# A change to a kernel

A Trainium2 kernel in raw Bass. Each change is traced through the code before it is run; then its result is given, and at the end why.

## The inputs

From the reference program:

~~~python
D_MODEL = 1024
BATCH = 1
SEQ = 128
DEPTH = 2
DEC_BATCH = 1
DEC_SEQ = 512
PAST_LEN = 128
GRID_W = 64
MIX_WIDTH = D_MODEL
A_WIDTH = MIX_WIDTH // 2
B_WIDTH = MIX_WIDTH - A_WIDTH
DK = 128
DV = 128
H_A = A_WIDTH // DV
N_DIR = 2
CHUNK = 64
N_POOL_GROUPS = 4
POOL_GROUP = D_MODEL // N_POOL_GROUPS
POOL_WINDOWS = (2, 4, 8, 16)
D_FF = 2816
N_MOD = 6
N_EVEN = (DEPTH + 1) // 2
N_ODD = DEPTH // 2
EPS = 1e-6
DT_MIN = 0.001
DT_MAX = 0.1
QKV_END = 3 * A_WIDTH
GATE_END = QKV_END + A_WIDTH
BETA_END = GATE_END + N_DIR * H_A
ALPHA_END = BETA_END + N_DIR * H_A
BG_END = ALPHA_END + B_WIDTH
CG_END = BG_END + B_WIDTH
IN_AB = CG_END + B_WIDTH
kernel_name = "hybrid_deltanet_shortconv_pool_diffusion_step"
_drawn_inputs = setup_inputs
def setup_inputs(seed: int = 0) -> dict:
    key = jax.random.key(seed)
    ks = jax.random.split(key, 24)
    f32 = jnp.float32
    def nrm(k, shape, s):
        return jax.random.normal(k, shape, f32) * s
    dt = jnp.exp(jax.random.uniform(ks[9], (N_EVEN, N_DIR, H_A), f32)
                 * (math.log(DT_MAX) - math.log(DT_MIN)) + math.log(DT_MIN))
    dt_bias = dt + jnp.log(-jnp.expm1(-dt))
    a_log = jnp.log(jax.random.uniform(ks[10], (N_EVEN, N_DIR, H_A), f32, 1.0, 16.0))
    return {
        "x_prompt": nrm(ks[0], (BATCH, SEQ, D_MODEL), 1.0),
        "x_sample": nrm(ks[1], (DEC_BATCH, DEC_SEQ, D_MODEL), 1.0),
        "state_delta": nrm(ks[2], (DEC_BATCH, N_EVEN, N_DIR, H_A, DK, DV), 0.05),
        "c": nrm(ks[3], (DEC_BATCH, D_MODEL), 1.0),
        "c_ctx": nrm(ks[4], (D_MODEL,), 1.0),
        "norm_mix_g": 1.0 + nrm(ks[5], (DEPTH, D_MODEL), 0.05),
        "norm_ffn_g": 1.0 + nrm(ks[6], (DEPTH, D_MODEL), 0.05),
        "w_ada": nrm(ks[7], (DEPTH, D_MODEL, N_MOD * D_MODEL), 0.5 * D_MODEL ** -0.5),
        "b_ada": nrm(ks[8], (DEPTH, N_MOD * D_MODEL), 0.02),
        "w_in_ab": nrm(ks[11], (N_EVEN, D_MODEL, IN_AB), D_MODEL ** -0.5),
        "conv_qkv": nrm(ks[12], (N_EVEN, 3, QKV_END), 3 ** -0.5),
        "a_log": a_log,
        "dt_bias": dt_bias,
        "o_norm_g": 1.0 + nrm(ks[13], (N_EVEN, DV), 0.05),
        "conv_b": nrm(ks[14], (N_EVEN, 3, B_WIDTH), 3 ** -0.5),
        "w_out_ab": nrm(ks[15], (N_EVEN, MIX_WIDTH, D_MODEL), MIX_WIDTH ** -0.5),
        "w_pool": nrm(ks[16], (N_ODD, N_POOL_GROUPS, POOL_GROUP, POOL_GROUP), POOL_GROUP ** -0.5),
        "pool_scale": 1.0 + nrm(ks[17], (N_ODD, D_MODEL), 0.1),
        "w_ffn_gate": nrm(ks[18], (DEPTH, D_MODEL, D_FF), D_MODEL ** -0.5),
        "w_ffn_up": nrm(ks[19], (DEPTH, D_MODEL, D_FF), D_MODEL ** -0.5),
        "ffn_conv": nrm(ks[20], (DEPTH, 3, D_FF), 3 ** -0.5),
        "w_ffn_down": nrm(ks[21], (DEPTH, D_FF, D_MODEL), D_FF ** -0.5),
        "final_norm_g": 1.0 + nrm(ks[22], (D_MODEL,), 0.05),
    }
def setup_inputs(seed=0):
    import zlib
    import numpy as np
    out = dict(_drawn_inputs(seed))
    spreads = {}
    factors = {'state_delta': 5.135, 'norm_ffn_g': 2.958, 'o_norm_g': 7.749, 'pool_scale': 4.495}
    for name, (base, spread) in spreads.items():
        noise = np.random.default_rng([zlib.crc32(name.encode()), seed]).standard_normal(out[name].shape)
        drawn = base * np.exp(spread * noise) if base else spread * noise
        out[name] = jnp.asarray(drawn.astype(out[name].dtype))
    for name, factor in factors.items():
        out[name] = (out[name] * factor).astype(out[name].dtype)
    return out
~~~

## The kernel

This version passes the check below. Parts that the changes do not touch are left out, as marked.

~~~python
from contextlib import ExitStack
import numpy as np
import concourse.bass as bass
from concourse import mybir
P = 128
D = 1024
KD = D // P
SEQ_S, SEQ_P = 512, 128
GRID_W = 64
ROWS = SEQ_S // GRID_W
S0 = 1
P0 = S0 + SEQ_S + 1
W = P0 + SEQ_P + 2
HALF = W // 2
RANGES = [(S0, SEQ_S, 0), (P0, SEQ_P, 1)]
NH, DK = 4, 128
NQKV, NGATE, NB = 12, 4, 4
D_FF = 2816
NF = D_FF // P
# ... lines 20 to 25 stand in the diff
NT = len(TILES)
LEVELS = 7
PADW = 8
# ... lines 29 to 35 stand in the diff
ALU = mybir.AluOpType
ACT = mybir.ActivationFunctionType
ds = bass.ds
# ... lines 39 to 47 left out
def plan():
    at = dict(u=0, A=PRIMED, B=PRIMED, C=PRIMED, f=0)
# ... lines 50 to 53 left out
    for layer in range(2):
# ... lines 55 to 68 left out
class Steps:
    def __init__(self, eng, sem):
        self.eng, self.sem, self.done, self.more = eng, sem, 0, 0
    def tick(self, ins):
# ... lines 73 to 79 stand in the diff
        assert self.done - self.start == self.per, (self.done - self.start, self.per)
        self.more = 0
        self.done = self.start + n * self.per
def build(nc, t):
    ctx = ExitStack()
    with ctx:
        def sb(name, shape, dt=F32):
            return ctx.enter_context(nc.sbuf_tensor(name, shape, dt))
        def sem(name):
            return ctx.enter_context(nc.semaphore(name))
        x = sb("x", [P, KD, W])
        raw = [sb(f"raw{s}", [P, SLOT]) for s in range(2)]
        whi = [sb(f"whi{s}", [P, SLOT], F32R) for s in range(2)]
        wlo = [sb(f"wlo{s}", [P, SLOT], F32R) for s in range(2)]
        ada_raw = [sb(f"ada_raw{s}", [P, SLOT]) for s in range(2)]
        cols = sb("cols", [P, NCOLS])
        const = sb("const", [P, 4, P])
        mod = sb("mod", [P, 2, 6, KD, 2])
        silu_c = sb("silu_c", [P, KD, 2])
        c_parts = sb("c_parts", [P, 2, KD, 4], F32R)
        warm = sb("warm", [P, 1])
# ... lines 101 to 103 left out
        bias = sb("bias", [P, 2])
# ... lines 105 to 107 left out
        ident, tri_u, tri_l, ones = (const[:, j, :] for j in range(4))
        eps_col, scale_col = bias[:, 0:1], bias[:, 1:2]
        work = sb("work", [P, 10, W])
# ... lines 111 to 116 stand in the diff
        flat = work[:, :, :].rearrange("p a b -> p (a b)")
        chain = [[flat[:, (2 * j + c) * 512:(2 * j + c + 1) * 512].rearrange("p (h e) -> p h e", h=NH)
                  for c in range(2)] for j in range(6)]
        dec, mt, tt, btx, bty, ys = chain
# ... lines 121 to 124 left out
        off_h = nc.sbuf_base
        size_h = 2 * KD * W * 4
        hhi = nc.alloc_sbuf_tensor_at("hhi", [P, KD, W], F32R, offset=off_h)
        hlo = nc.alloc_sbuf_tensor_at("hlo", [P, KD, W], F32R, offset=off_h + size_h // 2)
# ... lines 129 to 131 left out
        off_m = off_h + size_h
# ... lines 133 to 138 left out
        o3 = o2 + max(NT * 4096, 8 * W * 4)
        sgate = nc.alloc_sbuf_tensor_at("sgate", [P, NGATE, W], F32, offset=o3)
        yb = nc.alloc_sbuf_tensor_at("yb", [P, NB, W], F32, offset=o3 + NGATE * W * 4)
        o4 = o3 + (NGATE + NB) * W * 4
        lmask = nc.alloc_sbuf_tensor_at("lmask", [P, 2 * LEVELS, P], F16, offset=o4)
# ... lines 144 to 149 stand in the diff
        inv_at = off_m + 2 * KD * W * 4
# ... lines 151 to 157 stand in the diff
        bank = [ps[:, j, :].rearrange("p (h e) -> p h e", h=NH) for j in range(8)]
        def halves(ap):
# ... lines 160 to 171 left out
        g_o = col("o_norm")
# ... lines 173 to 180 left out
        s_const = sem("const_loaded")
# ... lines 182 to 186 left out
        s_ada = [sem(f"ada_loaded{s}") for s in range(4)]
# ... lines 188 to 190 left out
        s_unit = sem("units_multiplied")
        s_ev = {n: sem(f"pair{n}_read") for n in "ABC"}
        s_c_parts = sem("c_parts_ready")
        s_ada_hi = sem("ada_hi")
        s_ada_lo = sem("ada_lo")
        s_ada_pe = sem("ada_multiplied")
# ... lines 197 to 205 left out
        s_rstd = sem("rstd_ready")
        s_a = sem("normed_ready")
        s_aff = sem("modulated")
        s_hi = sem("h_hi_ready")
        s_h = sem("h_ready")
# ... lines 211 to 214 left out
        s_dve = sem("dve_steps")
# ... lines 216 to 218 left out
        s_fold = sem("scales_folded")
        s_lmask = sem("level_masks_loaded")
# ... lines 221 to 226 stand in the diff
        s_l2ln = sem("qk_logs")
        s_l2r = sem("qk_rsqrt")
        s_l2 = sem("qk_normed")
# ... lines 230 to 260 left out
        s_oT = sem("o_transposed")
        s_oy = sem("o_gated")
        s_yhi = sem("y_hi")
        s_yready = sem("y_ready")
# ... lines 265 to 273 left out
        done_order = [scan_tile(c, s) for c, s in done_visits]
        O_BANKS = (0, 1, 6, 7)
# ... lines 276 to 278 left out
        batches.append((ADA_LAST, 96 - ADA_LAST))
        batch_end = [sum(b) // 2 - 1 for b in batches]
        row_banks = [(4, 5)] + [(7, 7)] * (NT + 1)
        col_bank = [0] + [7] * (NT + 1)
        def batch_of(n):
# ... lines 284 to 289 stand in the diff
        @block.sync
        def _(sp):
            def load(u, s, src, n=SLOT):
                sp.wait_ge(s_split, u - 1)
                sp.dma_start(raw[s][:, 0:n], src).then_inc(s_raw[s], 16)
            def load_ada(n, s):
# ... lines 296 to 313 stand in the diff
                sp.dma_start(ada_raw[s][:], t["w_ada"][ADA_FIRST + s]).then_inc(s_ada[s], 16)
            sp.dma_start(lmask[:], t["lmask"]).then_inc(s_lmask, 16)
            with sp.Fori(1, 14) as i:
                for s in range(2):
                    load(i * 2 + s, s, t["w_in"][i * 2 + s])
            sp.wait_ge(s_split, 28)
            for s in range(2):
                sp.dma_start(raw[s][:], t["w_ada"][ADA_FIRST + 2 + s]).then_inc(s_ada[2 + s], 16)
# ... lines 322 to 324 left out
            sp.wait_ge(s_ada_lo, ADA_LAST)
            for c in range(2):
                sp.dma_start(ss[c], t["state"][:, c]).then_inc(s_state, 16)
# ... lines 328 to 330 left out
            for c in range(2):
                sp.wait_ge(s_st[c], NT)
                sp.dma_start(t["new_state"][:, c], sp_[c]).then_inc(s_nst, 16)
# ... lines 334 to 336 left out
            sp.wait_ge(s_nst, 32)
            for s in range(2):
                load_ada_direct(ADA_LAST + s, s)
            for layer in range(2):
                if layer == 1:
# ... lines 342 to 352 stand in the diff
                    with sp.Fori(1 if (layer, g) == (1, 0) else 0, nf) as i:
                        for s in range(2):
                            load(i * 2 + (u + s), s, t["w_gu"][i * 2 + (2 * f0 + s)])
                    if layer == 0 and g == 0:
                        sp.wait_ge(s_unit, SEG["up", 0, 0]["u"])
                        sp.dma_start(inv_n[:], t["inv_n"]).then_inc(s_inv, 16)
# ... lines 359 to 362 left out
            for k in range(KD):
                sp.wait_ge(s_ychunk, k + 1)
                for (c0, n, cd) in RANGES:
                    sp.dma_start(t["y"][:, k, SEQ_S * cd:SEQ_S * cd + n], yout[:, k, c0:c0 + n]).then_inc(s_out, 16)
            sp.wait_ge(s_out, 16 * 2 * KD)
            sp.wait_ge(s_nst, 32)
        @block.gpsimd
        def _(pool):
            def split(u, half_u, s, n=SLOT, guard=True):
                pool.wait_ge(s_raw[s], half_u * 16 + 16)
                if guard:
                    pool.wait_ge(s_unit, u - 1)
                pool.sem_inc(s_go, 1)
                nc.gpsimd.tensor_scalar(whi[s][:, 0:n], raw[s][:, 0:n], 1.0, 0.0,
                                        ALU.mult, ALU.add).then_inc(s_whi, 1)
                pool.wait_ge(s_whi, u + 1)
                nc.gpsimd.tensor_tensor(wlo[s][:, 0:n], raw[s][:, 0:n], whi[s][:, 0:n].bitcast(F32),
                                        ALU.subtract).then_inc(s_split, 1)
            def split_pairs(u, n_pairs, n=SLOT, first=0):
                with pool.Fori(first, n_pairs) as i:
# ... lines 383 to 391 stand in the diff
                split(s, 0, s, guard=False)
            split_pairs(0, 14, first=1)
            pool.wait_ge(s_lmask, 16)
            def level_blocks(n, lv):
                for c in range(2):
# ... lines 397 to 402 left out
                    nc.gpsimd.tensor_tensor(bt[c][(LEVELS * n + lv) % 2], mt[c], level_mask(c, lv),
                                            ALU.mult).then_inc(s_bt[c], 1)
            def mask_attention(n):
                pool.wait_ge(s_am, 2 * n + 2)
                for c in range(2):
                    a = attn[:, 2 * n + c]
                    nc.gpsimd.tensor_tensor(a, a, tri_mask(c), ALU.mult).then_inc(s_at[c], 1)
# ... lines 410 to 421 left out
            pool.wait_ge(s_ada_pe, ADA_LAST)
            for s in range(2):
                split(u + s, u // 2, s)
            for s in range(NT):
                for c in range(2):
# ... lines 427 to 433 left out
                    for h in range(NH):
                        j = tl * 8 + c * NH + h
                        last = nc.gpsimd.tensor_scalar(kg[c][:, h], ktok[:, tl, h], ekg[:, j:j + 1], 1.0,
                                                       ALU.mult, ALU.mult)
                    last.then_inc(s_kg[c], 1)
            split_pairs(u, 4, first=1)
# ... lines 440 to 445 stand in the diff
        @block.tensor
        def _(pe):
            def products(pr, s, tiles, hi, lo, ks, wait_k=None):
                last = None
                for j, (tile, k) in enumerate(zip(tiles, ks)):
# ... lines 451 to 460 left out
            def ada(n):
                b = batch_of(n)
                s = n % 2
                if n == batches[b][0] and b:
# ... lines 465 to 473 stand in the diff
            def ada_columns(g):
                b = batch_of(2 * g)
                pe.wait_ge(s_ada_cp, g + 1)
                for h in range(2):
                    at = ADA_COLS + 2 * (2 * g + h - batches[b][0])
                    last = nc.tensor.matmul(ps[:, col_bank[b], at:at + 2], ada_rows[:, h * P:(h + 1) * P],
                                            col("sel")[0:4], start=True, stop=True)
                last.then_inc(s_ada_t, 1)
# ... lines 482 to 491 stand in the diff
                pe.wait_ge(s_acc, 9 * (q + 1))
                if q:
                    pe.wait_ge(s_mod, (None, NT + 1, NT + 1, NT + 2, NT + 2)[q])
                for b in range(2):
# ... lines 496 to 501 stand in the diff
                if g:
# ... lines 503 to 510 stand in the diff
                products("AB"[s], s, range(KD), hhi, hlo, range(KD), wait_k).then_inc(s_unit, 1)
            with pe.Fori(0, NQKV // 2) as i:
                for s in range(2):
                    in_unit(i * 2 + s, i, s, (lambda j: pe.wait_ge(s_h, PRIMED + j + 1)) if s == 0 else None)
# ... lines 515 to 558 left out
            def prepare(n, p):
                c0 = TILES[n]
# ... lines 561 to 627 left out
            for s in range(NT):
                for c in range(2):
                    tl = scan_tile(c, s)
                    c0 = TILES[tl]
# ... lines 632 to 695 left out
            for layer in range(2):
# ... lines 697 to 712 left out
                for g, nf in enumerate(GROUPS):
                    b = SEG["up", layer, g]
                    hr = 8 if layer == 0 else 24
                    with pe.Fori(0, nf) as i:
                        for s in range(2):
                            pe.wait_ge(s_split, i * 2 + (b["u"] + s + 1))
                            pe.wait_ge(s_ev["AB"[s]], i + b["AB"[s]])
                            wait_k = (lambda j: pe.wait_ge(s_h, PRIMED + hr + j + 1)) if s == 0 and g == 0 else None
                            products("AB"[s], s, range(KD), hhi, hlo, range(KD), wait_k).then_inc(s_unit, 1)
# ... lines 722 to 725 left out
        def _(act):
            own = Steps(act, s_act)
            def rsqrt_of_sums(q):
                own.sync()
                own.tick(nc.scalar.activation(warm[:], eps_col, ACT.Ln))
                act.wait_ge(s_norm, q + 1)
                if q:
                    act.wait_ge(s_a, 8 * q)
                own.tick(nc.scalar.activation(halves(rstd), pair["X"], ACT.Ln, bias=eps_col, scale=1.0 / D))
# ... lines 735 to 756 stand in the diff
                        act.wait_ge(name_of[s], i * base[s][1] + (base[s][0] + 1))
                        act.wait_ge(s_acc, i * 2 + (9 * q + 1))
                        nc.scalar.activation(sq[s], x[:, i * 2 + s, :], ACT.Square).then_inc(s_sq, 1)
            def squares_after(q, seg):
# ... lines 761 to 775 stand in the diff
                    act.wait_ge(s_ada_t, g)
                nc.scalar.activation(ada_rows[:], ada_row(2 * g), ACT.Copy)\
                    .then_inc(s_ada_cp, 1)
# ... lines 779 to 792 stand in the diff
                for s in range(2):
                    act.wait_ge(s_unit, i * 2 + (s + 1))
                    act.wait_ge(s_conv, i * 2 + PRIMED)
                    nc.scalar.activation(halves(pad[s]), pair["AB"[s]], ACT.Copy).then_inc(s_ev["AB"[s]], 1)
                    act.wait_ge(s_conv, i * 2 + (PRIMED + s + 1))
                    nc.scalar.activation(qkv[:, i * 2 + s, :], cv[s], ACT.Silu).then_inc(s_silu, 1)
            with act.Fori(0, NGATE // 2) as i:
                for s in range(2):
                    act.wait_ge(s_unit, i * 2 + (NQKV + s + 1))
# ... lines 802 to 808 left out
            nc.scalar.activation(tiles(tmp_a), bav[:, :, 0:8], ACT.Exp, scale=-1.0).then_inc(s_ga, 1)
# ... lines 810 to 840 left out
            for u in range(8):
                act.wait_ge(s_l2ln, PRIMED + u + 1)
                nc.scalar.activation(lnn[:, u, :], lnn[:, u, :], ACT.Exp, scale=-0.5,
                                     bias=scale_col if u < 4 else 0.0).then_inc(s_l2r, 1)
# ... lines 845 to 887 left out
            for s in range(NT):
                for c in range(2):
# ... lines 890 to 893 left out
                    for h in range(NH):
                        j = tl * 8 + c * NH + h
                        last = nc.scalar.activation(to[c][:, h], bank[4 * c + 1][:, h], ACT.Copy,
                                                    scale=egc[:, j:j + 1])
                    last.then_inc(s_t[c], 1)
                for c in range(2):
                    tl = scan_tile(c, s)
                    act.wait_ge(s_tr3[c], s + 1)
                    for h in range(NH):
                        j = tl * 8 + c * NH + h
                        last = nc.scalar.activation(vn[c][:, h], bank[4 * c][:, h], ACT.Copy, scale=beta[:, j:j + 1])
                    last.then_inc(s_vn[c], 1)
# ... lines 906 to 911 stand in the diff
            own.sync()
            nc.scalar.activation(ssq[:, 1], ssq[:, 1], ACT.Exp, scale=-0.5).then_inc(s_orr, 1)
            for j in range(NB):
                nc.scalar.activation(hhi[:, 4 + j, :], yb[:, j, :], ACT.Copy).then_inc(s_yhi, 1)
# ... lines 916 to 922 stand in the diff
                if layer == 1:
                    rsqrt_of_sums(2)
                    def pool_modulate(k):
                        act.wait_ge(s_a, 16 + k + 1)
                        for (pc, c0, n, cd) in POOL_RANGES:
                            last = nc.scalar.activation(hp[:, k, pc:pc + n], pad[k % 2][:, c0:c0 + n], ACT.Identity,
                                                        bias=mod[:, 1, 0, k, cd:cd + 1],
                                                        scale=mod[:, 1, 1, k, cd:cd + 1])
                        last.then_inc(s_aff, 1)
# ... lines 932 to 937 left out
                    for k in range(KD):
                        if k + 1 < KD:
                            pool_modulate(k + 1)
                        act.wait_ge(s_mixed, k + 1)
                        nc.scalar.activation(hhi[:, k, :], h32[k % 2], ACT.Copy).then_inc(s_hi, 1)
# ... lines 943 to 961 left out
        def _(dve):
            own = Steps(dve, s_dve)
# ... lines 964 to 989 left out
            def add_batch(b):
# ... lines 991 to 993 left out
                else:
                    dve.wait_ge(s_ada_pe, first + n)
# ... lines 996 to 1003 left out
            def apply_norm(q, lo0):
                dve.wait_ge(s_rstd, q + 1)
                def normed(k, s, waited):
                    dve.wait_ge(s_aff, waited)
# ... lines 1008 to 1023 stand in the diff
                own.tick(nc.vector.scalar_tensor_tensor(out=dst[:, 1:W - 1], in0=src[:, 0:W - 2], scalar=taps[0],
                                                        in1=dst[:, 1:W - 1], op0=ALU.mult, op1=ALU.add))
                own.sync()
                nc.vector.scalar_tensor_tensor(out=dst[:, 1:W - 1], in0=src[:, 2:W], scalar=taps[2],
                                               in1=dst[:, 1:W - 1], op0=ALU.mult, op1=ALU.add)\
                    .then_inc(s_conv, 1)
            def zero_pads(bufs):
                for v in bufs:
                    for a, b in ((0, S0), (S0 + SEQ_S, P0), (P0 + SEQ_P, W)):
                        last = nc.vector.memset(v[:, a:b], 0.0)
                return last
            nc.vector.memset(eps_col, EPS).then_inc(s_fill, 1)
            nc.vector.memset(scale_col, -0.5 * float(np.log(DK))).then_inc(s_fill, 1)
            zero_pads(h32 + cv).then_inc(s_fill, 1)
# ... lines 1038 to 1043 left out
            nc.vector.tensor_tensor(c_parts[:, 0, :, 2:4], silu_c[:], c_parts[:, 0, :, 0:2].bitcast(F32),
                                    ALU.subtract).then_inc(s_c_parts, 1)
# ... lines 1046 to 1062 left out
            dve.wait_ge(s_cols, 16)
            own.tick(nc.vector.tensor_copy(wba_hi[:], w_ba))
            own.sync()
# ... lines 1066 to 1072 stand in the diff
            fold_scale(0, 0, g_mix).then_inc(s_fold, 1)
            apply_norm(0, 0)
            with dve.Fori(0, NQKV // 2) as i:
                own.enter(i, 4)
                for s in range(2):
                    dve.wait_ge(s_ev["AB"[s]], i + (PRIMED + 1))
                    dve.wait_ge(s_silu, i * 2 + PRIMED)
# ... lines 1080 to 1099 left out
            with dve.Fori(0, 2) as i:
                own.enter(i, 4)
                for s in range(2):
                    u0 = NQKV + NGATE + 3 * s
                    pc, ph = "AB"[s], "BA"[s]
# ... lines 1105 to 1180 left out
            for s in range(NT):
# ... lines 1182 to 1200 left out
                for c in range(2):
                    tl = scan_tile(c, s)
                    dve.wait_ge(s_t[c], s + 1)
                    if first_visit(c, s):
                        nc.vector.tensor_tensor(osum[:, tl], to[c], bank[4 * c + 3], ALU.add).then_inc(s_to[c], 1)
# ... lines 1206 to 1212 left out
            for n in range(NT):
                o = osum[:, done_order[n]]
                nc.vector.tensor_tensor(o, o, ssq[:, 1, n * NH:(n + 1) * NH].unsqueeze(2).to_broadcast([P, NH, P]),
                                        ALU.mult).then_inc(s_on, 1)
            for v in (hhi, hlo):
                for a, b in ((0, S0), (S0 + SEQ_S, P0), (P0 + SEQ_P, W)):
                    nc.vector.memset(v[:, 0:NH, a:b].bitcast(F32), 0.0)
            for j in range(NB):
# ... lines 1221 to 1235 stand in the diff
            def pooled(k):
                gi = k // 2
                win = 2 << gi
                src, m = hp[:, k, :], WP
                for lv in range(gi + 1):
                    m -= 1 << lv
                    dst = psum_w[:, lv % 2, :]
                    own.tick(nc.vector.tensor_tensor(dst[:, 0:m], src[:, 0:m], src[:, (1 << lv):(1 << lv) + m],
# ... lines 1244 to 1265 stand in the diff
                        nc.vector.memset(hp[:, :, a:a + PADW], 0.0)
                    dve.wait_ge(s_rstd, 3)
                    dve.wait_ge(s_inv, 16)
                    b = SEG["pool"]
                    def pool_update(m):
                        n = "CB"[m % 2]
                        if m % 4 < 3:
                            dve.wait_ge(s_pm, 3 * (m // 4) + m % 4 + 1)
                        else:
                            dve.wait_ge(s_unit, b["u"] + m // 4 + 1)
                        for bk, pc, ln, xc, cd in PIECES:
                            last = nc.vector.scalar_tensor_tensor(
                                out=x[:, m, xc:xc + ln], in0=pair[n][:, bk, pc:pc + ln],
                                scalar=mod[:, 1, 2, m, cd:cd + 1], in1=x[:, m, xc:xc + ln],
# ... lines 1280 to 1300 stand in the diff
                    dve.wait_ge(s_mod, NT + 2)
                    fold_scale(1, 1, g_ffn).then_inc(s_fold, 1)
# ... lines 1303 to 1307 left out
                for g, nf in enumerate(GROUPS):
                    b = SEG["up", layer, g]
                    u, f = b["u"], b["f"]
                    with dve.Fori(0, nf) as i:
                        own.enter(i, 2)
                        dve.wait_ge(s_ev["A"], i + (b["A"] + 1))
                        dve.wait_ge(s_silu, i + (PRIMED + NQKV + f))
                        conv(pad[0], cv[0], [tap_ffn[:, layer, j, ds(i + GROUP_AT[g], 1)] for j in range(3)])
                        dve.wait_ge(s_silu, i + (PRIMED + NQKV + f + 1))
                        dve.wait_ge(s_unit, i * 2 + (u + 2))
                        dve.wait_ge(s_hid_hi, i + (f + PRIMED))
                        nc.vector.tensor_tensor(halves(h32[0]), halves(cv[1]), pair["B"], ALU.mult)\
                            .then_inc(s_ev["B"], 1)
                        dve.wait_ge(s_hid_hi, i + (f + PRIMED + 1))
# ... lines 1322 to 1335 left out
def kernel(**inputs):
# ... lines 1337 to 1366 left out
    w_ada = np.concatenate([a["w_ada"][0], a["w_ada"][1]], axis=1)
# ... lines 1368 to 1388 left out
    for name, (at, n) in COLS.items():
# ... lines 1390 to 1411 left out
    for gi in range(4):
        w = 2 << gi
        for c0, n, _ in RANGES:
# ... lines 1415 to 1430 left out
~~~

## The check

Each version is built for the chip and then run in the instruction-level simulator with its race detector on. The run must end, and the outputs must be finite and agree with the reference within bounds. A version can fail by a data race, a semaphore race, a deadlock, NaN or inf, wrong values, a read of memory that it has not written, or a refusal by the build. The simulator fills memory that was never written with NaN and refuses most reads of bytes that still belong to an earlier tile.

## Change 1, to the kernel above

~~~diff
--- before.py
+++ after.py
@@ -20,6 +20,7 @@
 ADA_COLS = 2 * P
 ADA_FIRST = 16
 ADA_LAST = 80
+ADA_POOL = 7
 GROUPS = [8, 7, 7]
 EPS = 1e-6
 TILES = [S0 + P * t for t in range(SEQ_S // P)] + [P0]
@@ -29,7 +30,7 @@
 WP = PADW + SEQ_S + PADW + SEQ_P + PADW
 POOL_RANGES = [(PADW, S0, SEQ_S, 0), (PADW + SEQ_S + PADW, P0, SEQ_P, 1)]
 SLOT = KD * P
-PRIMED = 2
+PRIMED = 4
 F32 = mybir.dt.float32
 F32R = mybir.dt.float32r
 F16 = mybir.dt.float16
@@ -73,7 +74,8 @@
         ins.then_inc(self.sem, 1)
         self.done += 1
     def sync(self, back=0):
-        self.eng.wait_ge(self.sem, self.more + self.done - back)
+        if self.done:
+            self.eng.wait_ge(self.sem, self.more + self.done - back)
     def enter(self, i, per):
         self.start, self.per, self.more = self.done, per, i * per
     def leave(self, n):
@@ -111,6 +113,7 @@
         pad = [work[:, 0, :], work[:, 1, :]]
         cv = [work[:, 2, :], work[:, 3, :]]
         h32 = [work[:, 4, :], work[:, 5, :]]
+        hb = h32 + cv
         sq = [work[:, 6, :], work[:, 7, :]]
         acc = work[:, 8, :]
         rstd = work[:, 9, :]
@@ -144,6 +147,8 @@
         end_m = o4 + 2 * LEVELS * P * 2
         ada_first = nc.alloc_sbuf_tensor_at("ada_first", [P, ADA_FIRST, SLOT], F32, offset=off_m)
         pe_tab = nc.alloc_sbuf_tensor_at("pe_tab", [P, 4, ROWS + GRID_W], F32, offset=off_h)
+        more = [nc.alloc_sbuf_tensor_at(f"more{j}", [P, SLOT], F32R, offset=off_h + 2048 + j * SLOT * 4)
+                for j in range(4)]
         assert ADA_FIRST * SLOT * 4 <= o4 - off_m
         hidhi = nc.alloc_sbuf_tensor_at("hidhi", [P, KD, W], F32R, offset=off_m)
         hidlo = nc.alloc_sbuf_tensor_at("hidlo", [P, KD, W], F32R, offset=off_m + KD * W * 4)
@@ -151,7 +156,9 @@
         yout = nc.alloc_sbuf_tensor_at("yout", [P, KD, W], F32, offset=off_m)
         inv_n = nc.alloc_sbuf_tensor_at("inv_n", [P, 4, W], F32, offset=inv_at)
         hp = nc.alloc_sbuf_tensor_at("hp", [P, KD, WP], F32, offset=inv_at + 4 * W * 4)
-        psum_w = nc.alloc_sbuf_tensor_at("psum_w", [P, 3, WP], F32, offset=off_m)
+        psum_w = nc.alloc_sbuf_tensor_at("psum_w", [P, 4, WP], F32, offset=off_m)
+        ada_pool = nc.alloc_sbuf_tensor_at("ada_pool", [P, ADA_POOL, SLOT], F32, offset=off_m + 4 * WP * 4)
+        assert 4 * WP * 4 + ADA_POOL * SLOT * 4 <= 2 * KD * W * 4
         assert inv_at + 4 * W * 4 + KD * WP * 4 <= end_m and end_m <= nc.sbuf_usable_end, end_m
         ps = ctx.enter_context(nc.psum_tensor("ps", [P, 8, 512], F32))
         pair = {n: ps[:, 2 * j:2 * j + 2, 0:HALF] for j, n in enumerate("ABCX")}
@@ -221,6 +228,8 @@
         s_nst = sem("new_states_written")
         s_zero = sem("prompt_states_zero")
         s_pm = sem("pool_products")
+        s_mean = sem("pool_means")
+        s_ada_pool = sem("ada_pool_loaded")
         s_mixed = sem("pool_mixed")
         s_l2sq = sem("qk_squares")
         s_l2sum = sem("qk_square_sums")
@@ -284,6 +293,9 @@
             return next(b for b in range(len(batches)) if n < sum(batches[b]))
         def ada_row(n):
             return ps[0:4, row_banks[batch_of(n)][n // 2 % 2], 0:ADA_COLS]
+        def ada_split(n):
+            j = n % 4 if n < ADA_FIRST else n % 2
+            return (whi + more[0:2])[j], (wlo + more[2:4])[j]
         def ada_source(n):
             return ada_first[:, n, :] if n < ADA_FIRST else (ada_raw + raw)[n % 4][:]
         block = ctx.enter_context(nc.Block())
@@ -296,18 +308,18 @@
                 sp.wait_ge(s_ada_lo, n + (ADA_FIRST - 3))
                 sp.dma_start((ada_raw + raw)[s][:], t["w_ada"][n + ADA_FIRST]).then_inc(s_ada[s], 16)
             def load_ada_direct(n, s):
-                sp.wait_ge(s_ada_pe, n - 1)
+                sp.wait_ge(s_ada_pe, n - 1 if n > ADA_LAST + 3 + ADA_POOL else min(n - 1, ADA_LAST + 2))
                 sp.dma_start(ada_raw[s][:], t["w_ada"][n]).then_inc(s_ada[s], 16)
             for sm in (*s_ev.values(), s_conv, s_silu, s_aff, s_h, s_hid_hi, s_l2ln):
                 sp.sem_inc(sm, PRIMED)
             sp.dma_start(cols[:], t["cols"]).then_inc(s_cols, 16)
             sp.dma_start(pe_tab[:], t["pe"]).then_inc(s_pe, 16)
             sp.dma_start(x[:], t["x"]).then_inc(s_x, 16)
+            sp.dma_start(const[:], t["const"]).then_inc(s_const, 16)
             n = ADA_FIRST // 4
             for q in range(4):
                 sp.dma_start(ada_first[:, n * q:n * (q + 1), :],
                              t["w_ada"][n * q:n * (q + 1)].rearrange("u p f -> p u f")).then_inc(s_ada1[q], 16)
-            sp.dma_start(const[:], t["const"]).then_inc(s_const, 16)
             for s in range(2):
                 sp.dma_start(raw[s][:], t["w_in"][s]).then_inc(s_raw[s], 16)
             for s in range(2):
@@ -342,11 +354,14 @@
                     u = SEG["pool"]["u"]
                     for s in range(2):
                         load(u + s, s, t["w_pool"][s])
+                    n = ADA_LAST + 2
+                    sp.wait_ge(s_unit, u)
+                    sp.dma_start(ada_pool[:], t["w_ada"][n:n + ADA_POOL].rearrange("u p f -> p u f"))\
+                        .then_inc(s_ada_pool, 16)
                     for s in range(2):
                         load(u + 2 + s, s, t["w_gu"][2 * NF + s])
-                    with sp.Fori(ADA_LAST // 2 + 1, 96 // 2) as i:
-                        for s in range(2):
-                            load_ada_direct(i * 2 + s, s)
+                    for n in range(ADA_LAST + 2 + ADA_POOL, 96):
+                        load_ada_direct(n, n % 2)
                 for g, nf in enumerate(GROUPS):
                     u = SEG["up", layer, g]["u"]
                     f0 = layer * NF + GROUP_AT[g]
@@ -383,9 +398,9 @@
                     for s in range(2):
                         split(i * 2 + (u + s), i + u // 2, s, n)
             def ada_lo(n):
-                s = n % 2
                 pool.wait_ge(s_ada_hi, n + 1)
-                nc.gpsimd.tensor_tensor(wlo[s][:], ada_source(n), whi[s][:].bitcast(F32),
+                hi, lo = ada_split(n)
+                nc.gpsimd.tensor_tensor(lo[:], ada_source(n), hi[:].bitcast(F32),
                                         ALU.subtract).then_inc(s_ada_lo, 1)
             pool.wait_ge(s_ada_pe, ADA_FIRST)
             for s in range(2):
@@ -440,6 +455,28 @@
             for layer in range(2):
                 if layer == 1:
                     split_pairs(SEG["pool"]["u"], 1)
+                    def pool_normed(k):
+                        pool.wait_ge(s_aff, PRIMED + 16 + max(k - 1, 0))
+                        nc.gpsimd.tensor_tensor(pad[k % 2], x[:, k, :], rstd, ALU.mult).then_inc(s_a, 1)
+                    def pool_lo(k):
+                        pool.wait_ge(s_hi, 16 + k + 1)
+                        nc.gpsimd.tensor_tensor(hlo[:, k, :], h32[k % 2], hhi[:, k, :].bitcast(F32),
+                                                ALU.subtract).then_inc(s_h, 1)
+                    pool.wait_ge(s_rstd, 3)
+                    pool_normed(0)
+                    pool_normed(1)
+                    for k in range(KD):
+                        if k + 2 < KD:
+                            pool_normed(k + 2)
+                        pool.wait_ge(s_mean, k + 1)
+                        for pc, c0, n, _ in POOL_RANGES:
+                            last = nc.gpsimd.tensor_tensor(h32[k % 2][:, c0:c0 + n],
+                                                           psum_w[:, 2 + k % 2, c0:c0 + n],
+                                                           hp[:, k, pc:pc + n], ALU.subtract)
+                        last.then_inc(s_mixed, 1)
+                        if k:
+                            pool_lo(k - 1)
+                    pool_lo(KD - 1)
                 for g, nf in enumerate(GROUPS):
                     split_pairs(SEG["up", layer, g]["u"], nf)
                     split_pairs(SEG["down", layer, g]["u"], 4, nf * P)
@@ -465,9 +502,9 @@
                     pe.wait_ge(s_mod, b)
                 pe.wait_ge(s_ada_lo, n + 1)
                 for k in range(4):
-                    for q, w in enumerate((whi, wlo)):
+                    for q, w in enumerate(ada_split(n)):
                         last = nc.tensor.matmul(ada_row(n), c_parts[:, q, 4 * s + k, :],
-                                                w[s][:, k * ADA_COLS:(k + 1) * ADA_COLS],
+                                                w[:, k * ADA_COLS:(k + 1) * ADA_COLS],
                                                 start=(s == 0 and k == 0 and q == 0),
                                                 stop=(s == 1 and k == 3 and q == 1))
                 last.then_inc(s_ada_pe, 1)
@@ -482,10 +519,17 @@
             def ada_direct(n):
                 if n == ADA_LAST:
                     pe.wait_ge(s_mod, NT + 1)
-                pe.wait_ge(s_ada[n % 2], 16 * ((ADA_LAST - ADA_FIRST) // 4 + (n - ADA_LAST) // 2 + 1))
+                j = n - (ADA_LAST + 2)
+                if 0 <= j < ADA_POOL:
+                    pe.wait_ge(s_ada_pool, 16)
+                    src = ada_pool[:, j, :]
+                else:
+                    use = 0 if j < 0 else (j - ADA_POOL + 1 + n % 2) // 2
+                    pe.wait_ge(s_ada[n % 2], 16 * ((ADA_LAST - ADA_FIRST) // 4 + use + 1))
+                    src = ada_raw[n % 2][:]
                 for k in range(KD):
                     at = ADA_COLS + 2 * (n - ADA_LAST)
-                    last = nc.tensor.matmul(ps[:, 7, at:at + 2], ada_raw[n % 2][:, k * P:(k + 1) * P],
+                    last = nc.tensor.matmul(ps[:, 7, at:at + 2], src[:, k * P:(k + 1) * P],
                                             silu_c[:, k, :], start=(k == 0), stop=(k == KD - 1))
                 last.then_inc(s_ada_pe, 1)
             def norm_sums(q):
@@ -496,6 +540,8 @@
                     last = nc.tensor.matmul(pair["X"][:, b], ones, acc[:, b * HALF:(b + 1) * HALF],
                                             start=True, stop=True)
                 last.then_inc(s_norm, 1)
+            pe.wait_ge(s_const, 16)
+            norm_sums(0)
             pe.wait_ge(s_c_parts, 1)
             for g in range(ADA_FIRST // 2):
                 ada(2 * g)
@@ -503,8 +549,6 @@
                     ada_columns(g - 1)
                 ada(2 * g + 1)
             ada_columns(ADA_FIRST // 2 - 1)
-            pe.wait_ge(s_const, 16)
-            norm_sums(0)
             def in_unit(u, half_u, s, wait_k=None):
                 pe.wait_ge(s_split, u + 1)
                 pe.wait_ge(s_ev["AB"[s]], half_u + PRIMED)
@@ -735,22 +779,24 @@
                 own.sync()
                 nc.scalar.activation(rstd, rstd, ACT.Exp, scale=-0.5).then_inc(s_rstd, 1)
             def modulate(q, layer, part):
-                rsqrt_of_sums(q)
+                if q:
+                    rsqrt_of_sums(q)
                 aff = 8 * q + PRIMED
                 hi0 = (0, 8, None, 24)[q] + PRIMED
-                with act.Fori(0, 4) as i:
-                    for s in range(2):
-                        k = i * 2 + s
-                        act.wait_ge(s_a, i * 2 + (8 * q + s + 1))
-                        act.wait_ge(s_h, i * 2 + (hi0 + s - 1))
-                        for c0, n, cd in RANGES:
-                            last = nc.scalar.activation(h32[s][:, c0:c0 + n], pad[s][:, c0:c0 + n], ACT.Identity,
-                                                        bias=mod[:, layer, 3 * part, ds(k, 1), cd],
-                                                        scale=mod[:, layer, 3 * part + 1, ds(k, 1), cd])
-                        last.then_inc(s_aff, 1)
-                    for s in range(2):
-                        act.wait_ge(s_aff, i * 2 + (aff + s + 1))
-                        nc.scalar.activation(hhi[:, i * 2 + s, :], h32[s], ACT.Copy).then_inc(s_hi, 1)
+                with act.Fori(0, 2) as i:
+                    for p in (0, 2):
+                        for s in range(p, p + 2):
+                            act.wait_ge(s_a, i * 4 + (8 * q + s + 1))
+                            act.wait_ge(s_h, i * 4 + (hi0 + s - 3))
+                            for c0, n, cd in RANGES:
+                                last = nc.scalar.activation(hb[s][:, c0:c0 + n], pad[s % 2][:, c0:c0 + n],
+                                                            ACT.Identity,
+                                                            bias=mod[:, layer, 3 * part, ds(i * 4 + s, 1), cd],
+                                                            scale=mod[:, layer, 3 * part + 1, ds(i * 4 + s, 1), cd])
+                            last.then_inc(s_aff, 1)
+                        for s in range(p, p + 2):
+                            act.wait_ge(s_aff, i * 4 + (aff + s + 1))
+                            nc.scalar.activation(hhi[:, i * 4 + s, :], hb[s], ACT.Copy).then_inc(s_hi, 1)
             def squares(q, name_of, base):
                 with act.Fori(0, 4) as i:
                     for s in range(2):
@@ -761,15 +807,15 @@
                 b = SEG[seg]
                 squares(q, (s_ev["C"], s_ev["B"]), ((b["C"], 1), (b["B"], 1)))
             def ada_hi(n):
-                s = n % 2
                 if n < ADA_FIRST:
                     if n % 4 == 0:
                         act.wait_ge(s_ada1[n // 4], 16)
                 else:
                     act.wait_ge(s_ada[n % 4], 16 * ((n - ADA_FIRST) // 4 + 1))
-                if n >= 2:
-                    act.wait_ge(s_ada_pe, n - 1)
-                nc.scalar.activation(whi[s][:], ada_source(n), ACT.Copy).then_inc(s_ada_hi, 1)
+                back = 4 if n < ADA_FIRST else 2
+                if n >= back:
+                    act.wait_ge(s_ada_pe, n - back + 1)
+                nc.scalar.activation(ada_split(n)[0][:], ada_source(n), ACT.Copy).then_inc(s_ada_hi, 1)
             def ada_copy(g):
                 act.wait_ge(s_ada_pe, 2 * g + 2)
                 if g:
@@ -779,14 +825,15 @@
             act.wait_ge(s_cols, 16)
             nc.scalar.activation(silu_c[:], cond, ACT.Silu).then_inc(s_silu_c, 1)
             squares(0, (s_x0, s_x0), ((0, 2), (1, 2)))
-            ada_hi(0)
-            ada_hi(1)
+            for n in range(4):
+                ada_hi(n)
+                if n == 1:
+                    rsqrt_of_sums(0)
             for g in range(ADA_FIRST // 2):
-                if g + 1 < ADA_FIRST // 2:
-                    ada_hi(2 * g + 2)
                 ada_copy(g)
-                if g + 1 < ADA_FIRST // 2:
-                    ada_hi(2 * g + 3)
+                for n in (2 * g + 4, 2 * g + 5):
+                    if n < ADA_FIRST:
+                        ada_hi(n)
             act.wait_ge(s_fold, 1)
             modulate(0, 0, 0)
             with act.Fori(0, NQKV // 2) as i:
@@ -906,6 +953,8 @@
                 for n, (_, s_done) in enumerate(done_visits):
                     if s_done == s - 1:
                         o_squares(n)
+            own.sync()
+            own.tick(nc.scalar.activation(warm[:], eps_col, ACT.Ln))
             o_squares(NT - 1)
             own.sync()
             own.tick(nc.scalar.activation(ssq[:, 1], ssq[:, 0], ACT.Ln, bias=eps_col, scale=1.0 / DK))
@@ -916,7 +965,7 @@
             for n in range(NT):
                 act.wait_ge(s_oy, n + 1)
                 c0 = TILES[done_order[n]]
-                nc.scalar.activation(hhi[:, 0:NH, c0:c0 + P], chain[n % 2][0], ACT.Copy).then_inc(s_yhi, 1)
+                nc.scalar.activation(hhi[:, 0:NH, c0:c0 + P], chain[n % 3][0], ACT.Copy).then_inc(s_yhi, 1)
             squares_after(1, "out")
             modulate(1, 0, 1)
             for layer in range(2):
@@ -1008,16 +1057,14 @@
                     nc.vector.tensor_tensor(pad[s], x[:, k, :], rstd, ALU.mult).then_inc(s_a, 1)
                 def lo(k, s, waited):
                     dve.wait_ge(s_hi, waited)
-                    nc.vector.tensor_tensor(hlo[:, k, :], h32[s], hhi[:, k, :].bitcast(F32),
+                    nc.vector.tensor_tensor(hlo[:, k, :], hb[s], hhi[:, k, :].bitcast(F32),
                                             ALU.subtract).then_inc(s_h, 1)
                 for s in range(2):
                     normed(s, s, 8 * q + PRIMED)
-                with dve.Fori(0, KD // 2 - 1) as i:
-                    for s in range(2):
-                        normed(i * 2 + (s + 2), s, i * 2 + (8 * q + PRIMED + s + 1))
-                        lo(i * 2 + s, s, i * 2 + (lo0 + s + 1))
-                for k in range(KD - 2, KD):
-                    lo(k, k % 2, lo0 + k + 1)
+                for k in range(KD):
+                    if k + 2 < KD:
+                        normed(k + 2, k % 2, 8 * q + PRIMED + k + 1)
+                    lo(k, k % 4, lo0 + k + 1)
             def conv(src, dst, taps, per=2):
                 own.tick(nc.vector.tensor_scalar(dst[:, 1:W - 1], src[:, 1:W - 1], taps[1], None, ALU.mult))
                 own.sync()
@@ -1066,7 +1113,8 @@
             own.tick(nc.vector.tensor_tensor(wba_lo[:], w_ba, wba_hi[:].bitcast(F32), ALU.subtract))
             for n in range(ADA_FIRST):
                 dve.wait_ge(s_ada_hi, n + 1)
-                nc.vector.tensor_tensor(wlo[n % 2][:], ada_source(n), whi[n % 2][:].bitcast(F32),
+                hi, lo = ada_split(n)
+                nc.vector.tensor_tensor(lo[:], ada_source(n), hi[:].bitcast(F32),
                                         ALU.subtract).then_inc(s_ada_lo, 1)
             add_batch(0)
             dve.wait_ge(s_mod, 1)
@@ -1221,15 +1269,23 @@
                 dve.wait_ge(s_yhi, j + 1)
                 nc.vector.tensor_tensor(hlo[:, 4 + j, :], yb[:, j, :], hhi[:, 4 + j, :].bitcast(F32),
                                         ALU.subtract).then_inc(s_yready, 1)
+            def gated(n):
+                c0 = TILES[done_order[n]]
+                dve.wait_ge(s_oT, n + 1)
+                if n >= 3:
+                    dve.wait_ge(s_yready, NB + n - 2)
+                nc.vector.scalar_tensor_tensor(out=chain[n % 3][0], in0=bank[O_BANKS[n % 4]], scalar=g_o,
+                                               in1=sgate[:, :, c0:c0 + P], op0=ALU.mult, op1=ALU.mult)\
+                    .then_inc(s_oy, 1)
+            gated(0)
             for n in range(NT):
                 c0 = TILES[done_order[n]]
-                dve.wait_ge(s_oT, n + 1)
-                nc.vector.scalar_tensor_tensor(out=chain[n % 2][0], in0=bank[O_BANKS[n % 4]], scalar=g_o,
-                                               in1=sgate[:, :, c0:c0 + P], op0=ALU.mult, op1=ALU.mult)\
-                    .then_inc(s_oy, 1)
+                if n + 1 < NT:
+                    gated(n + 1)
                 dve.wait_ge(s_yhi, NB + n + 1)
-                nc.vector.tensor_tensor(hlo[:, 0:NH, c0:c0 + P], chain[n % 2][0],
+                nc.vector.tensor_tensor(hlo[:, 0:NH, c0:c0 + P], chain[n % 3][0],
                                         hhi[:, 0:NH, c0:c0 + P].bitcast(F32), ALU.subtract).then_inc(s_yready, 1)
+            dve.wait_ge(s_yready, NB + NT)
             zero_pads(h32 + cv).then_inc(s_fill, 1)
             update_x("out", 0, 0, q=1)
             apply_norm(1, 8)
@@ -1244,22 +1300,13 @@
                                                      ALU.add))
                     own.sync()
                     src = dst
+                if k >= 2:
+                    dve.wait_ge(s_mixed, k - 1)
                 for pc, c0, n, _ in POOL_RANGES:
-                    own.tick(nc.vector.tensor_tensor(psum_w[:, 2, c0:c0 + n], src[:, pc - win // 2:pc - win // 2 + n],
-                                                     inv_n[:, gi, c0:c0 + n], ALU.mult))
-                own.sync()
-                for pc, c0, n, _ in POOL_RANGES:
-                    last = nc.vector.tensor_tensor(h32[k % 2][:, c0:c0 + n], psum_w[:, 2, c0:c0 + n],
-                                                   hp[:, k, pc:pc + n], ALU.subtract)
-                last.then_inc(s_mixed, 1)
-            def pool_normed(k):
-                if k > 1:
-                    dve.wait_ge(s_aff, PRIMED + 16 + k - 1)
-                nc.vector.tensor_tensor(pad[k % 2], x[:, k, :], rstd, ALU.mult).then_inc(s_a, 1)
-            def pool_lo(k):
-                dve.wait_ge(s_hi, 16 + k + 1)
-                nc.vector.tensor_tensor(hlo[:, k, :], h32[k % 2], hhi[:, k, :].bitcast(F32),
-                                        ALU.subtract).then_inc(s_h, 1)
+                    last = nc.vector.tensor_tensor(psum_w[:, 2 + k % 2, c0:c0 + n],
+                                                   src[:, pc - win // 2:pc - win // 2 + n],
+                                                   inv_n[:, gi, c0:c0 + n], ALU.mult)
+                last.then_inc(s_mean, 1)
             for layer in range(2):
                 if layer == 1:
                     for a in (0, PADW + SEQ_S, WP - PADW):
@@ -1280,21 +1327,15 @@
                                 op0=ALU.mult, op1=ALU.add)
                         last.then_inc(s_ev[n], 1)
                     clear_acc(3)
-                    pool_normed(0)
                     for k in range(KD):
-                        if k + 1 < KD:
-                            pool_normed(k + 1)
                         dve.wait_ge(s_aff, PRIMED + 16 + k + 1)
                         pooled(k)
-                        if k:
-                            pool_lo(k - 1)
                         if k % 2 and k > 1:
                             pool_update(k - 3)
                             pool_update(k - 2)
                         if k % 2 == 0 and k > 2:
                             for s in range(2):
                                 add_squares(k // 2 - 2, 3, s)
-                    pool_lo(KD - 1)
                     for s in range(2):
                         add_squares(KD // 2 - 2, 3, s)
                     add_batch(NT + 1)
~~~

### Trace

1. The hunks in order.
- `ADA_POOL = 7`; `PRIMED` 2 to 4; `sync` skips when `done` is 0.
- `hb = h32 + cv`. New `more` (over `hhi`), a fourth `psum_w` row, `ada_pool`, `s_mean`, `s_ada_pool` and `ada_split`.
- Sync: `load_ada_direct` bound changed, const loaded earlier, `ada_pool` load.
- Pool: `ada_lo` by `ada_split`; takes over `pool_normed`, the mean subtraction and `pool_lo`.
- PE: `ada`, `ada_direct` sources; `norm_sums(0)` first.
- Act: `modulate` over four buffers, `ada_hi` depth 4, early `rsqrt_of_sums(0)`, extra warm Ln, `chain[n % 3]`.
- DVE: `apply_norm` unrolled with `hb`, `gated` one ahead, a wait before `zero_pads`, `pooled` ends in `s_mean`.

2. Priming. `sp.sem_inc(sm, PRIMED)` gives 4, and the printed waits use the name. For `modulate` at k = i*4+s, `s_h >= hi0 + k - 3` asks for lo(k-4). At q=0, k=0 it asks 1 of 4; k=4 asks 5, lo(0); k=7 asks 8, lo(3). Each is the last reader of `hb[k%4]`. It closes.

3. Can `pad` be overwritten early? `normed(k + 2, k % 2, 8 * q + PRIMED + k + 1)`: normed(2) asks 5 at q=0, modulate 0 complete; normed(7) asks 10, modulate 5 complete. Act's first pair needs only `s_a` 1 and 2, so no cycle arises.

4. Early ada. `more` spans off_h+2048 to off_h+18432, above the 1152-byte `pe_tab` and inside the 20608-byte `hhi`. n=4 reuses slot 0 after `s_ada_pe >= 1`; n=15 asks 12, meaning 11 finished. Act writes `hhi` only after `ada_copy(7)` waited for `s_ada_pe` 16. Pool's first weight split also waits for 16. This closes.

5. Early norm. `norm_sums(0)` waits const and `s_acc` 9 and writes X, banks 6 and 7. Batch 0 rows use banks 4 and 5, columns bank 0. The skipped first `own.sync()` has no earlier tick to cover.

6. Direct ada. n=80,81 have use 0. n=82..88 read `ada_pool`. n=89: j=7, use (0+1+1)//2 = 1; n=90: (1+1)//2 = 1; n=91: (2+2)//2 = 2; n=95: j=13, (6+2)//2 = 4. Loads 89 and 90 wait for 82; 91 waits for 90. `ada_pool` ends at 10624+28672 = 39296 of 41216 bytes. Its load waits for `s_unit >= u`, after all layer 0 down products. Slots and counts agree.

7. Gated chain. `gated(3)` waits `s_yready` 4+1, lo(0) complete; `gated(4)` waits 6. `chain[2][0]` is flat 2048..2560, inside cv[1] (1932..2576). The later `zero_pads` waits for NB+NT = 9, so pad columns are cleared after the last chain read. `s_oT` follows the scan's PE work. It closes.

8. Pool phase. GpSimd touches only SBUF here, legal by the Trainium skill's PSUM page. `pool_normed(2)` asks `s_aff` 21, modulate 0. Subtraction k asks `s_mean` k+1. DVE's write of `psum_w[2 + k%2]` asks `s_mixed` k-1, so subtraction k-2 is complete. `pool_lo(k-1)` waits `s_hi` 16+k, after which `h32` may be reused at k+1. No cycle: k+1 is modulated before the wait for mixed k. The level write of the next `pooled` follows a same-engine read of `psum_w`; VectorE is a strict FIFO per the Trainium skill's PSUM page, and the read comes first. The dependent levels keep `own.sync()`.

9. q=3 asks `s_h` 25, while the pool phase ends at 28. Could act write h32[1] before pool_lo(7)? `rsqrt_of_sums(3)` needs sums, x updates and pool products, and those products consume every `s_h`. The order is transitive.

10. What do the new `hb[2]`, `hb[3]` hold in columns that `modulate` does not write? It writes only `RANGES`: 1..512 and 514..641. Then `nc.scalar.activation(hhi[:, i * 4 + s, :], hb[s], ACT.Copy)` copies all 644 columns. Columns 0, 513, 642 and 643 therefore depend on earlier contents.

11. For q=0 and q=1, `zero_pads(h32 + cv)` runs before the norm, and no printed line dirties cv between. For q=3, layer 0's FFN stands between: `conv(pad[0], cv[0], ...)` writes `dst[:, 1:W - 1]`, columns 1..642. At 513 the value is tap1*src[513] + tap0*src[512] + tap2*src[514]. The last two sources are real tokens, so cv[0][513] is nonzero, and likewise cv[0][642] through src[641]. h32[0] escapes this: it is `halves(cv[1]) * pair["B"]`, and B is zero where the input padding is zero.

12. Does anything clear cv before q=3? The printed pool section clears `hp` pads only and writes h32 on ranges. Lines 1303 to 1307 are left out; step 8's schedule still owes the last two updates, the last squares and `apply_norm` there. No printed line clears cv.

13. Consequence. In layer 1, `hhi`/`hlo` rows 2 and 6 take cv[0], with stale convolution data at 513 and 642; rows 3 and 7 take cv[1]. PE multiplies all columns into pair A, act copies to `pad[0]`, and `conv` reads `src[:, 2:W]` and `src[:, 0:W - 2]`. Column 512 takes tap2*src[513], column 514 takes tap0*src[513], column 641 takes tap2*src[642]. The last sample token and both end tokens of the prompt get gate inputs from garbage of ordinary size. The values are finite and were written, so neither NaN nor an unwritten read appears.

14. Ranking. The stale padding of step 11 holds on every schedule and ends in wrong boundary tokens of layer 1's FFN. The ordering questions close by their waits. The remaining doubts are whether an unprinted line clears cv and whether the bound tolerates three bad tokens. The forecast is wrong values.

Verdict before the run: it gives wrong values (chance of passing: 21 in 100).

### Result

The version failed with a data race.

~~~text
RaceCondition: Single-core race (core 0)
READ(hp_71) without proper synchronization with prior op WRITE(hp_71) which is DVE instruction #786, but this READ is only synchronized with DVE instructions through #785.
Prior Instruction I-9718 : DVE Memset out=[dt.float32@hp_71_set:[[5312, 128], [664, 8], [1, 8]]] mode=Const constant=0 
Current Instruction I-9726 : DVE TensorTensor wait:S[modulated]>=21 out=[dt.float32@psum_w_72_set:[[2656, 128], [1, 663]]] in=[dt.float32@hp_71_set:[[5312, 128], [1, 663]], dt.float32@hp_71_set+1:[[5312, 128], [1, 663]]] op=AluOpType.add  update:S[dve_steps]++1
  Fi
~~~

## Trying a fix

DVE instruction #786 is the memset of `hp[:, :, 0:8]`; #785 is the last DVE instruction covered by wait `modulated` >= 21. The reader is `pooled(0)`'s first add, over columns 0 to 663. Previously `pool_normed(0)` on DVE followed the memsets, and its `s_a` led through modulation to that wait. Moving it to GpSimd cut this; step 8 trusted queue order. A counted DVE instruction after the memsets must be awaited; `own` supplies it. Two reuses lost their waits likewise: `pooled(k+1)` may overwrite the level row read by mean k, and subtraction k overwrites `h32` read by `pool_lo(k-2)`; `s_mean` and `s_h` order them. Steps 11-13's stale `cv` padding needs clearing, so that clear carries the tick.

~~~diff
--- before.py
+++ after.py
@@ -470,4 +470,6 @@
                             pool_normed(k + 2)
                         pool.wait_ge(s_mean, k + 1)
+                        if k > 1:
+                            pool.wait_ge(s_h, PRIMED + 16 + k - 1)
                         for pc, c0, n, _ in POOL_RANGES:
                             last = nc.gpsimd.tensor_tensor(h32[k % 2][:, c0:c0 + n],
@@ -1294,4 +1296,6 @@
                 win = 2 << gi
                 src, m = hp[:, k, :], WP
+                if k:
+                    dve.wait_ge(s_mean, k)
                 for lv in range(gi + 1):
                     m -= 1 << lv
@@ -1314,4 +1318,6 @@
                     dve.wait_ge(s_rstd, 3)
                     dve.wait_ge(s_inv, 16)
+                    own.tick(zero_pads(cv))
+                    own.sync()
                     b = SEG["pool"]
                     def pool_update(m):
~~~

The tick follows all three `hp` memsets on DVE, so its wait covers them before any level. `s_mean` >= k and `s_h` >= 19 + k count only earlier instructions of the waiting engine, so neither adds a cycle. The `cv` clear comes after `s_rstd` 3, likely past every layer 0 reader, and keeps the boundary tokens right. Unprinted lines may hide another order that `s_a` from DVE had supplied, such as the modulation columns; a pass is likelier than not. Chance of passing: 72 in 100.

The patched version passed the check.

The run confirms that the patched lines pass together, though not on a chip; the `s_mean` wait, the `s_h` wait and the `cv` clear were not tested alone. The tick and `own.sync()` cure the reported pair with a completion wait. "step 8 trusted queue order" fits only `psum_w`; that step does not treat the `hp` memsets. "count only earlier instructions of the waiting engine" holds for `s_mean`, but 20 of the counts in `s_h` are Sync's priming and DVE's `apply_norm`; all of these come before the pool phase, so that wait still adds no cycle. The forecast's "likely" and its remark on modulation columns rest on left-out lines.

## Why change 1 failed

The rule is the checker's, in its message: program order on DVE alone does not order a read after a write, so a wait or an explicit drain must cover the write's completion. The Trainium skill's VectorE page states a like hazard. Before the change, Act's `s_aff` followed a wait on DVE's `s_a`, and so covered the unmarked memsets.

On a chip the named pair is probably harmless: the same page measured that one intervening DVE op removes the stale read, and three more memsets stand between. Not run.

The trace in hindsight. The forecast was right that the version fails, but named another fault than the one reported. Step 8 followed `pool_normed` only on its new engine and never listed what its removal took from DVE. Step 12 quoted nothing of the `hp` memsets beyond "clears `hp` pads only", and step 14 declared "The ordering questions close by their waits". The printed memset without `then_inc`, beside the removed `.then_inc(s_a, 1)`, showed the gap.

Step 8 also closed the `psum_w` reuse with "strict FIFO". `pooled(0)` reads `psum_w[:, 0]` in its mean and `pooled(1)` rewrites it with no completion wait; the old code had `own.sync()` after the mean. Likewise `s_hi` starts `pool_lo(k-1)` but does not show that its read of `h32` ended before a later subtraction into the same buffer. Both are likely further reports of the checker; the patched version orders both, and neither was run alone.

The second fault of steps 10 to 13, stale `cv` padding at q = 3, fits the printed lines, but lines 1303 to 1307 are left out. The patched version clears that padding with `zero_pads(cv)`; no run shows the wrong values without it.

To carry over. When an instruction with an increment moves to another engine, list the earlier unmarked writes on the old engine that its increment covered through a chain of waits, and look for a completion wait between each of them and its next reader, same-engine readers included.
